# A change to a kernel

A Trainium2 kernel in Tile. Each change is traced through the code before it is run; then its result is given, and at the end why.

## The inputs

From the reference program:

~~~python
D_MODEL = 1024
BATCH = 1
SEQ = 128
DEPTH = 1
DEC_BATCH = 1
DEC_SEQ = 1024
PAST_LEN = 128
GRID_W = 64
HEAD_DIM = 64
N_HEADS_A = 8
N_KV_A = 2
N_HEADS_B = 8
N_KV_B = 2
WIDTH_A = N_HEADS_A * HEAD_DIM
WIDTH_B = N_HEADS_B * HEAD_DIM
MIX_WIDTH = WIDTH_A + WIDTH_B
KV_W_A = N_KV_A * HEAD_DIM
KV_W_B = N_KV_B * HEAD_DIM
SPLIT_SIZES = (WIDTH_A, KV_W_A, KV_W_A, WIDTH_A, WIDTH_B, KV_W_B, KV_W_B, WIDTH_B)
SPLIT_IDX = tuple(int(v) for v in np.cumsum(SPLIT_SIZES)[:-1])
IN_WIDTH = int(sum(SPLIT_SIZES))
Q_BLOCK = 128
WINDOW = 128
ROPE_THETA = 10000.0
EPS = 1e-6
NEG_INF = -1e30
kernel_name = "hybrid_parallel_gqa_window_diffusion_step"
_drawn_inputs = setup_inputs
def setup_inputs(seed: int = 0) -> dict:
    key = jax.random.key(seed)
    ks = jax.random.split(key, 20)
    f32 = jnp.float32
    nrm = lambda k, shape, s: jax.random.normal(k, shape, f32) * s
    return {
        "x_prompt": nrm(ks[0], (BATCH, SEQ, D_MODEL), 1.0),
        "x_sample": nrm(ks[1], (DEC_BATCH, DEC_SEQ, D_MODEL), 1.0),
        "cache_k_a": nrm(ks[2], (DEC_BATCH, DEPTH, PAST_LEN, N_KV_A, HEAD_DIM), 1.0),
        "cache_v_a": nrm(ks[3], (DEC_BATCH, DEPTH, PAST_LEN, N_KV_A, HEAD_DIM), 1.0),
        "cache_k_b": nrm(ks[4], (DEC_BATCH, DEPTH, PAST_LEN, N_KV_B, HEAD_DIM), 1.0),
        "cache_v_b": nrm(ks[5], (DEC_BATCH, DEPTH, PAST_LEN, N_KV_B, HEAD_DIM), 1.0),
        "c": nrm(ks[6], (DEC_BATCH, D_MODEL), 1.0),
        "c_ctx": nrm(ks[7], (D_MODEL,), 1.0),
        "w_mod": nrm(ks[8], (DEPTH, D_MODEL, 3 * D_MODEL), 0.02),
        "b_mod": nrm(ks[9], (DEPTH, 3 * D_MODEL), 0.02),
        "norm_gain": 1.0 + nrm(ks[10], (DEPTH, D_MODEL), 0.02),
        "w_in": nrm(ks[11], (DEPTH, D_MODEL, IN_WIDTH), D_MODEL ** -0.5),
        "qn_a": 1.0 + nrm(ks[12], (DEPTH, HEAD_DIM), 0.02),
        "kn_a": 1.0 + nrm(ks[13], (DEPTH, HEAD_DIM), 0.02),
        "qn_b": 1.0 + nrm(ks[14], (DEPTH, HEAD_DIM), 0.02),
        "kn_b": 1.0 + nrm(ks[15], (DEPTH, HEAD_DIM), 0.02),
        "sink_b": nrm(ks[16], (DEPTH, N_HEADS_B), 0.5),
        "w_out": nrm(ks[17], (DEPTH, MIX_WIDTH, D_MODEL), MIX_WIDTH ** -0.5),
    }
def setup_inputs(seed=0):
    import zlib
    import numpy as np
    out = dict(_drawn_inputs(seed))
    spreads = {}
    factors = {'cache_k_a': 8.0,
     'cache_v_a': 8.0,
     'cache_k_b': 7.668,
     'cache_v_b': 6.31,
     'norm_gain': 3.059,
     'qn_a': 8.0,
     'kn_a': 2.791,
     'qn_b': 8.0,
     'kn_b': 3.039,
     'sink_b': 8.0}
    for name, (base, spread) in spreads.items():
        noise = np.random.default_rng([zlib.crc32(name.encode()), seed]).standard_normal(out[name].shape)
        drawn = base * np.exp(spread * noise) if base else spread * noise
        out[name] = __import__('jax').numpy.asarray(drawn.astype(out[name].dtype))
    for name, factor in factors.items():
        out[name] = (out[name] * factor).astype(out[name].dtype)
    return out
~~~

## The kernel

This version passes the check below. Parts that the changes do not touch are left out, as marked.

~~~python
from contextlib import ExitStack
import numpy as np
import concourse.bass as bass
import concourse.tile as tile
from concourse import mybir
from concourse._compat import with_exitstack
F32 = mybir.dt.float32
F32R = mybir.dt.float32r
BF16 = mybir.dt.bfloat16
AF = mybir.ActivationFunctionType
ALU = mybir.AluOpType
AX = mybir.AxisListType
PSUM = bass.MemoryType.PSUM
DRAM = bass.MemoryType.DRAM
P = 128
D = 1024
KT = D // P
HD = 64
NT = 9
TOK = NT * P
NL = 8
GRID_W = 64
THETA = 10000.0
EPS = 1e-6
NEG = -1e30
CQ = {0: 0, 1: 1280}
# ... lines 27 to 33 stand in the diff
SPLIT_LAG = 2
# ... lines 35 to 46 stand in the diff
        e = ins.engine
        if engines is not None and e not in engines:
            continue
        if e in last:
            tc.add_manual_dep(ins, last[e].name,
                              mybir.DependencyInfo(mybir.DependencyClass.NoSync, mybir.DependencyReason.DATA),
# ... lines 53 to 66 stand in the diff
    gate_row = dram.tile([2, D], F32, name="gate_row")
    agenda = {}
    now = [0]
    def later(n, f):
        agenda.setdefault(now[0] + n, []).append(f)
    def tick():
        now[0] += 1
        for f in agenda.pop(now[0], ()):
            f()
    ps = ctx.enter_context(tc.tile_pool(name="ps", bufs=1, space=PSUM))
    BANKS = {"A": 2, "B": 2, "C": 2, "D": 1, "E": 1}
    turn = {"mm": 0, "tr": 0}
    startup, mm_tags = [True], ["BCCAAB"]
    def bank(tag, name):
        return ps.tile([P, 512], F32, tag=tag, name=name, bufs=BANKS[tag])
    def bank_mm(name):
        turn["mm"] += 1
        return bank(mm_tags[0][turn["mm"] % len(mm_tags[0])], name)
    def bank_tr(name):
        turn["tr"] += 1
        return bank("CDCE"[turn["tr"] % 4] if startup[0] else "DE"[turn["tr"] % 2], name)
    cst = ctx.enter_context(tc.tile_pool(name="cst", bufs=1))
    ident_r = cst.tile([P, P], F32R, name="ident_r")
    ident_b = cst.tile([P, P], BF16, name="ident_b")
    maskt = cst.tile([P, 2, P], BF16, name="maskt")
    sink = cst.tile([P, 8], F32, name="sink")
    nsink = cst.tile([P, 8], F32, name="nsink")
    mhalf = cst.tile([P, 8], F32, name="mhalf")
    nc.vector.memset(mhalf, -0.5)
# ... lines 96 to 102 stand in the diff
    p1 = ExitStack()
    hp = p1.enter_context(tc.tile_pool(name="hT", bufs=1))
    h_hi = hp.tile([P, KT, TOK], F32R, name="h_hi")
    h_lo = hp.tile([P, KT, TOK], F32R, name="h_lo")
    gain4 = hp.tile([P, 4, HD], F32, name="gain4")
    gsw4 = hp.tile([P, 4, HD], F32, name="gsw4")
    a_mod = hp.tile([P, KT, 2], F32, name="a_mod")
    b_col = hp.tile([P, KT, 2], F32, name="b_col")
    silc = hp.tile([P, 16], F32, name="silc")
# ... lines 112 to 114 left out
    class Weights:
        def __init__(self, cols, tag):
            self.pools = [(wrp, WRAW)] * KT
            self.cols, self.tag, self.hi, self.lo, self.raw = cols, tag, [], [], []
        def load(self):
            k = len(self.raw)
            if k == KT:
                return
            pool, bufs = self.pools[k]
            raw = pool.tile([P, 512], F32, tag="raw", name=f"raw{self.tag}_{k}", bufs=bufs)
            o = 0
            for c0, n in self.cols:
                nc.sync.dma_start(raw[:, o : o + n], w_in[P * k : P * k + P, c0 : c0 + n])
                o += n
            self.raw.append(raw)
        def load_all(self):
            for _ in range(sum(n for _, n in set(self.pools))):
                self.load()
        def split(self):
            k = len(self.hi)
            h = wp.tile([P, 512], F32R, tag="whi", name=f"whi{self.tag}_{k}")
            l = wp.tile([P, 512], F32R, tag="wlo", name=f"wlo{self.tag}_{k}")
            nc.scalar.copy(h, self.raw[k])
            eng = nc.gpsimd if self.tag in POOL_LO and k % 2 else nc.vector
            eng.tensor_tensor(l, self.raw[k], h, op=ALU.subtract)
            self.hi.append(h)
            self.lo.append(l)
            self.load()
# ... lines 143 to 179 stand in the diff
        sil2 = silc.rearrange("p (c k) -> p k c", c=2)
        sil32 = st.tile([P, KT, 32], F32, name="sil32", bufs=1)
# ... lines 182 to 190 stand in the diff
            for k in range(KT):
                a = 32 * (k % 4)
                nc.tensor.matmul(pm[a : a + 32, 0:256], sil32[:, k, :], wm[j][:, k].rearrange("p s n -> p (s n)"),
                                 start=(k < 4), stop=(k >= 4), tile_position=(0, a))
            mrows[j] = st.tile([P, 256], F32, tag="mrows", name=f"mrows{j}")
            nc.scalar.copy(mrows[j], pm[:, 0:256])
        def modulate(j):
            pm = bank_tr(f"pm{j}")
            for s in range(2):
                nc.tensor.matmul(pm[:, 2 * s : 2 * s + 2], mrows[j][:, P * s : P * s + P], sel, start=True, stop=True)
            nc.vector.tensor_scalar(a_mod[:, j, :], pm[:, 0:2], bsc1[:, j : j + 1], colt[:, 16 + j : 17 + j],
# ... lines 202 to 222 stand in the diff
            nc.vector.tensor_scalar(hf[:, :w], px[:, :w], a_mod[:, j, cond : cond + 1],
# ... lines 224 to 265 stand in the diff
            nc.vector.tensor_scalar(gain4[:, i, :], gain4[:, i, :], 0.125, None, op0=ALU.mult)
        gv = gain4.rearrange("p a (b s f) -> p (a b) s f", s=2, f=16)
        gw = gsw4.rearrange("p a (b s f) -> p (a b) s f", s=2, f=16)
        nc.vector.tensor_copy(gw[:, :, 0, :], gv[:, :, 1, :])
        nc.vector.tensor_copy(gw[:, :, 1, :], gv[:, :, 0, :])
        nc.scalar.dma_start(sink, sink_b.to_broadcast([P, 8]))
        nc.vector.tensor_scalar(nsink, sink, -1.0, None, op0=ALU.mult)
        mt32 = st.tile([P, 2, P], F32, name="mt32", bufs=1)
        nc.scalar.dma_start(mt32, k_maskt)
        nc.gpsimd.tensor_copy(maskt, mt32)
        for i in range(2):
            nc.gpsimd.memset(m_nat[i].bitcast(F32), 0.0)
            nc.vector.tensor_scalar(kl_nat[i], xn[1][:, 0:260].rearrange("p (a b) -> p a b", a=4), 0.0, 1.0,
                                    op0=ALU.mult, op1=ALU.add)
    def rope_products(pool, qn, nh, tab_c, tab_s, t, name, bufs=2):
        cb = tab_c[:, t - 1, :].unsqueeze(1).to_broadcast([P, nh, HD])
        ra = pool.tile([P, nh, HD], F32, tag="ra", name=f"ra_{name}", bufs=bufs)
        nc.gpsimd.tensor_tensor(ra, qn, cb, op=ALU.mult)
        rb = pool.tile([P, nh, HD], F32, tag="rb", name=f"rb_{name}", bufs=bufs)
# ... lines 285 to 291 left out
    def rope_tables(pool, which, wait):
        out = []
        for n, src, g in (("tcos", k_cos, gain4), ("tsin", k_sin, gsw4)):
            tab = pool.tile([P, NL, HD], F32, name=f"{n}{which}", bufs=1)
            nc.sync.dma_start(tab, src)
            later(wait, lambda tab=tab, g=g: nc.vector.tensor_tensor(
                tab, tab, g[:, which, :].unsqueeze(1).to_broadcast([P, NL, HD]), op=ALU.mult))
            out.append(tab)
        return out
    beside = [0.0, 0.0, []]
    def block(out, mm, nxt, end):
        for half in range(2):
            tick()
            for k in range(4 * half, 4 * half + 4):
                mm(k)
                if end and k >= SPLIT_LAG:
                    nxt.split()
                beside[0] += beside[1]
                while beside[0] >= 1.0 and beside[2]:
                    beside[0] -= 1.0
                    beside[2].pop(0)()
        if end:
# ... lines 314 to 340 stand in the diff
            pqv = pq.rearrange("p (h d) -> p h d", d=HD)
            v = {}
            def squares():
                sq = qt.tile([P, 8, HD], F32, tag="sq", name=f"sq{nm}")
                nc.scalar.activation(sq, pqv, AF.Square)
                ss = qt.tile([P, 8], F32, tag="ss", name=f"ss{nm}")
                nc.vector.tensor_reduce(ss, sq, axis=AX.X, op=ALU.add)
                v["r"] = rsqrt_mean(qt, ss, HD, 8, nm)
            def scale():
                qn = qt.tile([P, 8, HD], F32, tag="qn", name=f"qn{nm}")
                nc.vector.tensor_tensor(qn, pqv, v["r"].unsqueeze(2).to_broadcast([P, 8, HD]), op=ALU.mult)
                v["qn"] = qn
                if t:
                    v["rot"] = rope_products(qt, qn, 8, *tabs[m], t, nm)
            def high():
                qf = qt.tile([P, 8, HD], F32, tag="qf", name=f"qf{nm}")
                if t:
                    nc.vector.tensor_tensor(qf, *v["rot"], op=ALU.add)
# ... lines 359 to 365 stand in the diff
                nc.vector.tensor_tensor(v["qs"][:, :, 1, :], v["qf"], v["qs"][:, :, 0, :], op=ALU.subtract)
            def turned():
                qo = qt.tile([P, 1024], F32R, tag="qo", name=f"qo{nm}")
                for g in range(2):
                    ptq = bank_tr(f"pt{nm}_{g}")
                    for h in range(4):
                        nc.tensor.transpose(ptq[:, P * h : P * h + P].bitcast(F32R),
# ... lines 373 to 386 stand in the diff
                    nxt.load_all()
                    if m == 0:
# ... lines 389 to 421 stand in the diff
    khb = kv.tile([P, 2, 12, P], F32R, name="khb")
    klb = kv.tile([65, 2, 9, P], F32R, name="klb")
    khp = kv.tile([P, 4, P], F32R, name="khp")
    klp = kv.tile([65, 4, P], F32R, name="klp")
    v_hi = kv.tile([P, 2, 20, 2, HD], F32R, name="v_hi")
    v_lo = kv.tile([P, 2, 20, HD], F32R, name="v_lo")
    POS = [0, 2, 3, 5, 6, 8, 9, 11]
    with tc.tile_pool(name="kt", bufs=2) as kt:
        W_GB.pools[WRAW : WRAW + 2] = [(kt, 2)] * 2
        sg_tile.append(lambda n: kt.tile([P, 4, 2, HD], F32R, tag="kh", name=n).rearrange(
            "p a b d -> p (a b d)").bitcast(F32))
        kc = kt.tile([P, 4, HD], F32, tag="kf", name="kc")
        vc = kt.tile([P, 4, HD], F32, tag="kf", name="vc").rearrange("p (m g) d -> p m g d", m=2)
        for m in range(2):
            for b in range(0, 20, 4):
                later(4 + b // 2 + m, lambda m=m, b=b: nc.gpsimd.tensor_scalar(
                    v_hi[:, m, b : b + 4, 1, :], gain4, 0.0, 1.0, op0=ALU.mult, op1=ALU.add))
# ... lines 439 to 441 left out
        tabs = []
        for n, src in (("kcos", k_cos), ("ksin", k_sin)):
            tabs.append(kt.tile([P, NL, HD], F32, name=n, bufs=1))
            nc.sync.dma_start(tabs[-1], src)
        def put_keys(kf, blk, idx, nm, n):
# ... lines 447 to 451 left out
            def low():
                nc.vector.tensor_tensor(kl_nat[idx % 2][:, :, 0:HD], kf, v["kh"][:, :, 0, :], op=ALU.subtract)
            def turned():
# ... lines 455 to 483 left out
        def key(pk, t, idx):
            nm = f"k{t}"
            pkv = pk.rearrange("p (m s g d) -> p m s g d", m=2, s=2, g=2)
            v = {}
            def squares():
                sq = kt.tile([P, 2, 2, HD], F32, tag="sq", name=f"sq{nm}", bufs=1)
                nc.scalar.activation(sq, pkv[:, :, 0], AF.Square)
                ss = kt.tile([P, 4], F32, tag="ss", name=f"ss{nm}")
# ... lines 492 to 499 left out
            def scale():
# ... lines 501 to 509 left out
            def final():
# ... lines 511 to 517 left out
                put_keys(kf, t if t else -1, idx, nm, 0)
                tick_now()
            for d, f in ((1, squares), (3, scale), (4, final)):
                later(d, f)
        def tick_now():
            for f in agenda.pop(now[0], ()):
                f()
        put_keys(kc, 0, 0, "c", 2)
        later(1, lambda: nc.scalar.copy(v_hi[:, :, 0:2, 0, :], vc))
        later(2, lambda: nc.vector.tensor_tensor(v_lo[:, :, 0:2, :], vc, v_hi[:, :, 0:2, 0, :], op=ALU.subtract))
        order = [0] + list(range(1, NT))
        for n, t in enumerate(order):
            if n == NT - 2:
                W_GB.load_all()
# ... lines 532 to 544 stand in the diff
        t, m, g = units[i]
        qt_ = qp.tile([P, 512], F32R, tag="qt", name=f"qt{i}", bufs=4)
        nc.sync.dma_start(qt_.bitcast(F32), q_dram[t][m][:, 512 * g : 512 * g + 512])
        qtile[i] = qt_
    def max_items(i):
        t, m, g = units[i]
        out = []
        def first():
            u_mx = qp.tile([P, 4, 3], F32, tag="mx", name=f"mx{i}")
            mxtile[i] = u_mx
        def item(h, b):
            if h == 0 and b == 0:
                first()
            mx = mxtile[i]
# ... lines 559 to 566 stand in the diff
            else:
                p0 = 0 if t == 1 else POS[t - 2]
                p1_ = 12 if t == NL else POS[t] + 1
# ... lines 570 to 576 stand in the diff
            nc.sync.dma_start(qb_[0:64, :].bitcast(F32), q_dram[t][m][0:64, 512 * g : 512 * g + 512])
            qbtile[i] = qb_
            mx = mxtile.pop(i)
            mn = m_nat[i % 2]
            ex = None
            if t > 0 and m == 0:
                m4 = qp.tile([P, 4], F32, tag="m4", name=f"m4{i}")
                nc.vector.tensor_reduce(m4, mx, axis=AX.X, op=ALU.max)
            else:
                m4 = mx[:, :, 0]
            if m == 0:
                nc.vector.tensor_scalar(mn[:, :, 0], m4, -1.0, None, op0=ALU.mult)
            else:
                hs = slice(4 * g, 4 * g + 4)
                nc.vector.scalar_tensor_tensor(mn[:, :, 0], m4, -1.0, nsink[:, hs], op0=ALU.mult, op1=ALU.min)
                ex = qp.tile([P, 4], F32, tag="ex", name=f"ex{i}")
                nc.vector.tensor_tensor(ex, mn[:, :, 0], sink[:, hs], op=ALU.add)
# ... lines 594 to 597 left out
            if m == 1:
                later(1, parts)
            later(TURN + m, transpose)
        def transpose():
            mn = m_nat[i % 2]
            pt = bank("E", f"ptm{i}")
# ... lines 604 to 612 stand in the diff
    mask32 = wrp.tile([P, 512], F32, tag="raw", name="mask32")
    nc.sync.dma_start(mask32, k_mask)
    later(2, lambda: nc.vector.tensor_copy(mask, mask32))
    for i in range(EARLY):
        u_load(i)
    beside[2] += [f for i in range(EARLY) for _, f in max_items(i)]
    beside[:2] = 0.0, (len(beside[2]) + 0.5) / 64
    for _ in gb:
# ... lines 621 to 627 left out
    w3 = ctx.enter_context(tc.tile_pool(name="w3", bufs=4, side="right"))
    wo = ctx.enter_context(tc.tile_pool(name="wo", bufs=1))
# ... lines 630 to 636 left out
    w2 = ctx.enter_context(tc.tile_pool(name="w2", bufs=2, side="right"))
    wo_hi = wo.tile([P, KT, D], F32R, name="wo_hi")
    wo_lo = wo.tile([P, KT, D], F32R, name="wo_lo")
    def load_wo(i):
        n, k = divmod(i, KT)
        cs = slice(512 * n, 512 * n + 512)
        raw = w2.tile([P, 512], F32, tag="yt", name=f"wraw{k}_{n}")
# ... lines 644 to 646 left out
    def blocks(t, m, g):
# ... lines 648 to 651 left out
        for b in range(9):
# ... lines 653 to 660 left out
            out.append((kh, kl, v_hi[:, m, j], v_lo[:, m, j, :], mi))
        return out
    sgl, pvb, og = {}, {}, {}
    nsl = [0]
    outq, held, rest = [], [0], [0.0]
    def load_gate(i):
        if i < NU:
            t, m, g = units[i]
# ... lines 669 to 675 stand in the diff
        s = bank("B", f"st{i}_{b}")
        nc.tensor.matmul(s, kh, qtile[i], start=True, stop=False)
        if mi is not None:
            nc.tensor.matmul(s, ident_b, maskt[:, mi, :].unsqueeze(1).to_broadcast([P, 4, P]),
                             start=False, stop=False)
        nc.tensor.matmul(s, kl, qbtile[i][0:65, :], start=False, stop=True)
        pe = w3.tile([P, 512], F32, tag="pe", name=f"pe{i}_{b}", bufs=2)
        nc.scalar.activation(pe, s, AF.Exp)
        ph = w3.tile([P, 512], F32R, tag="ph", name=f"ph{i}_{b}")
        nsl[0] += 1
        nc.scalar.copy(ph, pe)
        pl = w3.tile([P, 512], F32R, tag="pl", name=f"pl{i}_{b}")
        if nsl[0] % 4 == 0:
            later(1, lambda: nc.vector.tensor_tensor(pl, pe, ph, op=ALU.subtract))
# ... lines 690 to 692 left out
    def values(i, b, last, blk, ph, pl):
        t, m, g = units[i]
        _, _, vh, vl, _ = blk
# ... lines 696 to 711 left out
        def gated():
            rs = v["rs"]
            nc.vector.tensor_tensor(rs, rs, sgl.pop(i).rearrange("p h n -> p (h n)"), op=ALU.mult)
            load_gate(i + 2)
            of = w2.tile([P, 2, P], F32, tag="of", name=f"of{i}")
            pvv = pv[0:64, :].rearrange("p (c s n) -> p c s n", s=2, n=P)
            srv = rs.rearrange("p (c s n) -> p c s n", s=2, n=P)
            for s in range(2):
                nc.vector.tensor_tensor(of[64 * s : 64 * s + 64], pvv[:, :, s, :], srv[:, :, s, :], op=ALU.mult)
            v["of"] = of
        def parts():
            while held[0] == NOG:
                outq.pop(0)()
            held[0] += 1
            oh = ogp.tile([P, 2, P], F32R, tag="ogh", name=f"ogh{i}")
            ol = ogp.tile([P, 2, P], F32R, tag="ogl", name=f"ogl{i}")
            nc.scalar.copy(oh, v["of"])
            og.setdefault(t, []).append((oh, ol))
            later(1, lambda: nc.vector.tensor_tensor(ol, v["of"], oh, op=ALU.subtract))
# ... lines 731 to 744 stand in the diff
                nc.sync.dma_start(yt[n], x_tile[t][:, cs])
                gt[n] = gate[:, cs]
                if t == 0:
                    gt[n] = w3.tile([P, 512], F32, tag="pe", name=f"gt{n}", bufs=2)
                    nc.sync.dma_start(gt[n], gate_row[1:2, cs].to_broadcast([P, 512]))
            oh, ol = (a[:, k % 2, :] for a in og[t][k // 2])
            a, w = ((oh, wo_hi), (oh, wo_lo), (ol, wo_hi))[p]
            nc.tensor.matmul(po[n], a, w[:, k, cs], start=(k == 0 and p == 0), stop=(k == KT - 1 and p == 2))
# ... lines 753 to 759 stand in the diff
        if last:
            return [lambda n=n, k=k, p=p: mm(n, k, p)
                    for ks in ((0, 1, 2, 3, 4, 5), (6, 7)) for n in range(2) for k in ks for p in range(3)]
        return [lambda n=n, k=k, p=p: mm(n, k, p) for n in range(2) for k in range(KT) for p in range(3)]
    slots, start = [], []
    for i in range(NU):
# ... lines 766 to 772 stand in the diff
    for i in range(NU - 1, EARLY - 1, -1):
        at = start[i] - LEAD
        for cost, f in reversed(max_items(i)):
            at = min(at, free) - cost * MAXRATE
            free = at
            plan.append((i, at, f))
    plan.reverse()
    first, seen = 0, set()
    for n, (i, at, f) in enumerate(plan):
        ends = n + 1 == len(plan) or plan[n + 1][0] != i
        load_from = start[i - 3] - 1 if i >= 4 else 0
        done_from = max(start[i - 3] - 1, (start[i - 4] + LAG + 1) * units[i - 4][1]) if i >= 4 else 0
        lo = done_from if f.__name__ == "finish" else load_from
        first = max(first, int(at), lo, 0)
        if i not in seen:
            seen.add(i)
# ... lines 789 to 792 left out
    credit, live = 0.0, []
# ... lines 794 to 818 left out
def _consts():
    f = np.float32
    inv = (f(THETA) ** (-np.arange(16, dtype=f) / f(16))).astype(f)
    tok = np.arange(NL * P)
    row = (tok // GRID_W).astype(f)
    col = (tok % GRID_W).astype(f)
    ar, ac = row[:, None] * inv[None, :], col[:, None] * inv[None, :]
    ang = np.concatenate([ar, ar, ac, ac], axis=-1).astype(np.float64)
    sign = np.concatenate([-np.ones(16), np.ones(16)] * 2)
    lay = lambda a: np.ascontiguousarray(a.astype(f).reshape(NL, P, HD).transpose(1, 0, 2))
    i = np.arange(P)
    q, k = i[:, None], i[None, :]
    prev = np.where(k >= q, 0.0, NEG).astype(f)
    nxt = np.where(k <= q, 0.0, NEG).astype(f)
    z = np.zeros((P, 2 * P), f)
    return {
        "k_ident": np.eye(P, dtype=f),
        "k_cos": lay(np.cos(ang)),
        "k_sin": lay(np.sin(ang) * sign),
# ... lines 838 to 845 stand in the diff
    import concourse.bacc as _bacc
    import concourse.tile as _tile
    from concourse import mybir as _mybir
# ... lines 849 to 854 stand in the diff
        a = _np.ascontiguousarray(a)
        arrays[f"in_{name}_dram"] = a
        args.append(nc.dram_tensor(f"in_{name}_dram", a.shape, _mybir.dt.from_np(a.dtype), kind="ExternalInput").ap())
    for i, (shape, dtype) in enumerate(_OUTS):
        dt = _mybir.dt.from_np(_np.dtype(dtype))
        args.append(nc.dram_tensor(f"out_{i}_dram", shape, dt, kind="ExternalOutput").ap())
    with _tile.TileContext(nc) as tc:
        hybrid_step(tc, *args)
    r = _run(nc, [arrays], core_ids=[0])
    return tuple(r.results[0][f"out_{i}_dram"] for i in range(len(_OUTS)))
~~~

## The check

Each version is built for the chip and then run in the instruction-level simulator with its race detector on. The run must end, and the outputs must be finite and agree with the reference within bounds. A version can fail by a data race, a semaphore race, a deadlock, NaN or inf, wrong values, a read of memory that it has not written, or a refusal by the build. The simulator fills memory that was never written with NaN and refuses most reads of bytes that still belong to an earlier tile. Tile gives a tile its slot at its first write; tiles of one tag take their slots in the order in which the code first writes them, while other ready work may be reordered; a deadlock over slots is found when the kernel is built.

## Change 1, to the kernel above

~~~diff
--- before.py
+++ after.py
@@ -27,7 +27,7 @@
 CG = {0: 768, 1: 2048}
 CKV = {0: 512, 1: 1792}
 WRAW = 3
-ORDER = [1, 2, 3, 4, 5, 6, 7, 8, 0]
+PROMPT_AT = 32
 LAG = 3
 LEAD = 5
 EARLY = 4
@@ -35,12 +35,20 @@
 WO_RATE = 2.5
 TURN = 2
 PAUSE = 4.0
+QUERY_AT = ((0, 2, 3, 4, 5), (0, 2, 3, 4, 5))
+PAD = 3
+X_FROM = 0
+PROJ_SPLIT = 2
+SECOND = 4
+QS = 4
 MAXRATE = 1.35
 LOADLEAD = 5
 OUTRATE = 2.2
-PADRATE = 5
-POOL_LO = ("ga", "kv", "gb")
-NOG = 6
+PADRATE = 3
+POOL_LO = ("ga2", "kv", "gb")
+NOG = 7
+def place(t):
+    return (t - 1) % NT
 def in_order(tc, engines=None):
     last = {}
     for ins in tc.nc.cur_bb.bb.instructions:
@@ -53,14 +61,14 @@
                               reason="in_order")
         last[e] = ins
 @with_exitstack
-def hybrid_step(ctx, tc, x_prompt, x_sample, cache_k_a, cache_v_a, cache_k_b, cache_v_b, c, c_ctx,
-                w_mod, b_mod, norm_gain, w_in, qn_a, kn_a, qn_b, kn_b, sink_b, w_out,
+def hybrid_step(ctx, tc, x_prompt, x_sample, cache_k_a, cache_v_a, cache_k_b, cache_v_b,
+                cols, w_mod_ss, w_mod_g, b_mod, w_in, qn_a, kn_a, qn_b, kn_b, sink_b, w_out,
                 k_ident, k_cos, k_sin, k_mask, k_maskt,
                 y_prompt, y_sample, new_k_a, new_v_a, new_k_b, new_v_b):
     nc = tc.nc
     x_tile = [x_prompt[0]] + [x_sample[0, P * i : P * i + P, :] for i in range(NL)]
     y_tile = [y_prompt[0]] + [y_sample[0, P * i : P * i + P, :] for i in range(NL)]
-    w_mod, w_in, w_out = w_mod[0], w_in[0], w_out[0]
+    w_in, w_out = w_in[0], w_out[0]
     dram = ctx.enter_context(tc.tile_pool(name="dram", bufs=1, space=DRAM))
     q_dram = [[dram.tile([P, 1024], F32, name=f"qd{t}_{m}") for m in range(2)] for t in range(NT)]
     g_dram = dram.tile([16 * HD, TOK], F32, name="gd")
@@ -96,7 +104,7 @@
     m_nat = [cst.tile([P, 4, 34], F32R, name=f"m_nat{i}") for i in range(2)]
     def rsqrt_mean(pool, ss, n, width, name):
         ms = pool.tile([P, width], F32, tag="ms", name=f"ms_{name}")
-        nc.gpsimd.tensor_scalar(ms, ss, 1.0 / n, EPS, op0=ALU.mult, op1=ALU.add)
+        nc.vector.tensor_scalar(ms, ss, 1.0 / n, EPS, op0=ALU.mult, op1=ALU.add)
         r = pool.tile([P, width], F32, tag="rs", name=f"rs_{name}")
         nc.gpsimd.tensor_tensor(r, ms, mhalf[:, :width], op=ALU.pow)
         return r
@@ -143,37 +151,37 @@
     W_QA = Weights([(CQ[0], 512)], "qa")
     W_QB = Weights([(CQ[1], 512)], "qb")
     W_GA = Weights([(CG[0], 512)], "ga")
+    W_GA2 = Weights([(CG[0], 512)], "ga2")
     W_KV = Weights([(CKV[0], 256), (CKV[1], 256)], "kv")
     W_GB = Weights([(CG[1], 512)], "gb")
     def project(out, w, t, k):
-        tok = slice(P * t, P * t + P)
+        tok = slice(P * place(t), P * place(t) + P)
         nc.tensor.matmul(out, h_hi[:, k, tok], w.hi[k], start=(k == 0), stop=False)
         nc.tensor.matmul(out, h_hi[:, k, tok], w.lo[k], start=False, stop=False)
         nc.tensor.matmul(out, h_lo[:, k, tok], w.hi[k], start=False, stop=(k == KT - 1))
+    def gate_products(out, w, ch, ts, k):
+        cs = slice(P * ch, P * ch + P)
+        nc.tensor.matmul(out, w.hi[k][:, cs], h_hi[:, k, ts], start=(k == 0), stop=False)
+        nc.tensor.matmul(out, w.lo[k][:, cs], h_hi[:, k, ts], start=False, stop=False)
+        nc.tensor.matmul(out, w.hi[k][:, cs], h_lo[:, k, ts], start=False, stop=(k == KT - 1))
     FIRST = [1, 2, 3, 4]
-    first_ps = {}
     with tc.tile_pool(name="st", bufs=2, side="right") as st:
         ident = st.tile([P, P], F32, name="ident", bufs=1)
         nc.sync.dma_start(ident, k_ident)
         nc.vector.tensor_copy(ident_r, ident)
         nc.vector.tensor_copy(ident_b, ident)
-        cstack = st.tile([48, P], F32, name="cstack", bufs=1)
-        nc.scalar.dma_start(cstack[0:8, :], c.rearrange("a (k p) -> (a k) p", p=P))
-        nc.scalar.dma_start(cstack[8:16, :], c_ctx.rearrange("(k p) -> k p", p=P))
-        nc.scalar.dma_start(cstack[16:24, :], norm_gain.rearrange("a (k p) -> (a k) p", p=P))
-        nc.scalar.dma_start(cstack[24:48, :], b_mod.rearrange("a (k p) -> (a k) p", p=P))
+        colt = st.tile([P, 48], F32, name="colt", bufs=1)
+        nc.sync.dma_start(colt, cols)
+        def group_sum(out, eye):
+            nc.vector.tensor_tensor(out, eye[:, 0:2], eye[:, 32:34], op=ALU.add)
+            for a in (64, 96):
+                nc.vector.tensor_tensor(out, out, eye[:, a : a + 2], op=ALU.add)
         wm = []
         def load_wm(j):
             w = st.tile([P, KT, 2, P], F32, tag="wm", name=f"wm{j}", bufs=3)
-            for s, c0 in ((0, D), (1, 0)):
-                nc.sync.dma_start(
-                    w[:, :, s, :], w_mod[:, c0 + P * j : c0 + P * j + P].rearrange("(k p) n -> p k n", p=P))
+            nc.sync.dma_start(w, w_mod_ss[j])
             wm.append(w)
         load_wm(0)
-        ptc = bank_tr("ptc")
-        nc.tensor.transpose(ptc[:, 0:48], cstack, ident[0:48, 0:48])
-        colt = st.tile([P, 48], F32, name="colt", bufs=1)
-        nc.vector.tensor_copy(colt, ptc[:, 0:48])
         nc.scalar.activation(silc, colt[:, 0:16], AF.Silu)
         bsc1 = st.tile([P, 8], F32, name="bsc1", bufs=1)
         nc.vector.tensor_scalar(bsc1, colt[:, 32:40], 1.0, None, op0=ALU.add)
@@ -182,9 +190,7 @@
         nc.gpsimd.memset(sil32, 0.0)
         nc.vector.tensor_copy(sil32[:, :, 0:2], sil2)
         sel = st.tile([P, 2], F32, name="sel", bufs=1)
-        nc.vector.tensor_tensor(sel, ident[:, 0:2], ident[:, 32:34], op=ALU.add)
-        for a in (64, 96):
-            nc.vector.tensor_tensor(sel, sel, ident[:, a : a + 2], op=ALU.add)
+        group_sum(sel, ident)
         mrows = {}
         def modulate_rows(j):
             pm = bank_tr(f"pmr{j}")
@@ -202,21 +208,22 @@
                                     op0=ALU.add, op1=ALU.mult)
             nc.vector.tensor_scalar(b_col[:, j, :], pm[:, 2:4], colt[:, 24 + j : 25 + j], None, op0=ALU.add)
         xn = {}
+        def load_x(t):
+            xn[t] = st.tile([P, D], F32, name=f"xn{t}", bufs=1)
+            nc.sync.dma_start(xn[t], x_tile[t])
         def norm(t):
-            xm = st.tile([P, D], F32, name=f"xn{t}", bufs=1)
-            nc.sync.dma_start(xm, x_tile[t])
+            xm = xn[t]
             sq = st.tile([P, D], BF16, tag="sq", name=f"sq{t}", bufs=1)
             ss = st.tile([P, 1], F32, tag="ss", name=f"ss{t}")
             nc.scalar.activation(sq, xm, AF.Square, accum_out=ss)
             r = rsqrt_mean(st, ss, D, 1, f"x{t}")
             nc.vector.tensor_scalar(xm, xm, r, None, op0=ALU.mult)
-            xn[t] = xm
         def transposed(j, t0, n, cond):
             px = bank_tr(f"px{j}_{t0}")
             for i in range(n):
                 nc.tensor.transpose(px[:, P * i : P * i + P], xn[t0 + i][:, P * j : P * j + P], ident)
             w = P * n
-            dst = slice(P * t0, P * t0 + w)
+            dst = slice(P * place(t0), P * place(t0) + w)
             nc.scalar.activation(h_hi[:, j, dst], px[:, :w], AF.Identity,
                                  scale=a_mod[:, j, cond : cond + 1], bias=b_col[:, j, cond : cond + 1])
             hf = st.tile([P, 512], F32, tag="hf", name=f"hf{j}_{t0}", bufs=3)
@@ -224,42 +231,54 @@
                                     b_col[:, j, cond : cond + 1], op0=ALU.mult, op1=ALU.add)
             nc.gpsimd.tensor_tensor(h_lo[:, j, dst], hf[:, :w], h_hi[:, j, dst], op=ALU.subtract)
         for t in FIRST:
-            norm(t)
+            load_x(t)
+        W_GA.load()
         load_wm(1)
-        W_QA.load()
+        W_GA.load()
         load_wm(2)
-        W_QA.load()
         modulate_rows(0)
         modulate(0)
-        modulate_rows(1)
+        for t in FIRST:
+            norm(t)
         rest = [t for t in list(range(1, NT)) + [0] if t not in FIRST]
         second = [x for j in range(KT) for x in ((j, 5, 4, 0), (j, 0, 1, 1))]
-        for t in FIRST:
-            first_ps[t] = bank("AABB"[t - 1], f"pq0_{t}")
+        first_ps = [bank("AABB"[ch], f"pg0_{ch}_f") for ch in range(4)]
+        def first_gates(ch, k):
+            gate_products(first_ps[ch], W_GA, ch, slice(0, 512), k)
         for j in range(KT):
-            W_QA.split()
+            W_GA.split()
             transposed(j, 1, 4, 0)
             if j + 3 < KT:
                 load_wm(j + 3)
-            if j < 5:
-                norm(rest[j])
+            if X_FROM <= j < X_FROM + 5:
+                load_x(rest[j - X_FROM])
+            if X_FROM < j <= X_FROM + 5:
+                norm(rest[j - X_FROM - 1])
             if j:
-                for t in FIRST[0:2]:
-                    project(first_ps[t], W_QA, t, j - 1)
+                for ch in range(PROJ_SPLIT):
+                    first_gates(ch, j - 1)
+            if j == 0:
+                modulate_rows(1)
             if j + 1 < KT:
                 modulate(j + 1)
             if j + 2 < KT:
                 modulate_rows(j + 2)
             if j:
-                for t in FIRST[2:4]:
-                    project(first_ps[t], W_QA, t, j - 1)
-            if j >= 5:
-                for _ in range(4):
+                for ch in range(PROJ_SPLIT, 4):
+                    first_gates(ch, j - 1)
+            if j > X_FROM + 4:
+                for _ in range(SECOND):
                     transposed(*second.pop(0))
-        for t in FIRST:
-            project(first_ps[t], W_QA, t, KT - 1)
+        W_QA.load_all()
+        while len(second) > 4:
             transposed(*second.pop(0))
+        for ch in range(4):
+            first_gates(ch, KT - 1)
+            if second:
+                transposed(*second.pop(0))
         startup[0] = False
+        for _ in range(KT):
+            W_QA.split()
         for i, g in enumerate((qn_a, kn_a, qn_b, kn_b)):
             nc.scalar.dma_start(gain4[:, i, :], g.to_broadcast([P, HD]))
         for i in (0, 2):
@@ -314,27 +333,21 @@
             for k in range(SPLIT_LAG):
                 nxt.split()
     sg_tile = []
-    def gates(w, m, nxt):
-        for ch in range(4):
-            cs = slice(P * ch, P * ch + P)
-            for b in range(3):
-                ts = slice(384 * b, 384 * b + 384)
-                pg = bank_mm(f"pg{m}_{ch}_{b}")[:, 0:384]
-                def mm(k):
-                    nc.tensor.matmul(pg, w.hi[k][:, cs], h_hi[:, k, ts], start=(k == 0), stop=False)
-                    nc.tensor.matmul(pg, w.hi[k][:, cs], h_lo[:, k, ts], start=False, stop=False)
-                    nc.tensor.matmul(pg, w.lo[k][:, cs], h_hi[:, k, ts], start=False, stop=(k == KT - 1))
-                block(pg, mm, nxt, nxt and ch == 3 and b == 2)
-                def store(pg=pg, ch=ch, b=b, ts=ts):
-                    queue = (nc.scalar, nc.sync)[m]
-                    sg = sg_tile[-1](f"sg{m}_{ch}_{b}")[:, 0:384]
-                    nc.scalar.activation(sg, pg, AF.Silu)
-                    r0 = 512 * m + P * ch
-                    queue.dma_start(g_dram[r0 : r0 + P, ts], sg)
-                later(1, store)
-                yield
+    def put_gates(pg, m, ch, ts):
+        n = ts.stop - ts.start
+        sg = sg_tile[-1](f"sg{m}_{ch}_{ts.start}")[:, 0:n]
+        nc.scalar.activation(sg, pg, AF.Silu)
+        r0 = 512 * m + P * ch
+        (nc.scalar, nc.sync)[m].dma_start(g_dram[r0 : r0 + P, ts], sg)
+    def gates(w, m, nxt, t0, n):
+        pieces = [(ch, slice(a, a + n)) for ch in range(4) for a in range(t0, TOK, n)]
+        for ch, ts in pieces:
+            pg = bank_mm(f"pg{m}_{ch}_{ts.start}")[:, 0:n]
+            block(pg, lambda k: gate_products(pg, w, ch, ts, k), nxt, nxt and (ch, ts) == pieces[-1])
+            later(1, lambda pg=pg, ch=ch, ts=ts: put_gates(pg, m, ch, ts))
+            yield
     with tc.tile_pool(name="qt", bufs=2, side="right") as qt:
-        for w in (W_QB, W_GA, W_KV):
+        for w in (W_QB, W_GA2, W_KV):
             w.pools = [(qt, KT)] * KT
         def query(pq, m, t, tabs, n=1):
             nm = f"q{m}_{t}"
@@ -359,7 +372,7 @@
                 else:
                     nc.vector.tensor_tensor(
                         qf, v["qn"], gain4[:, 2 * m, :].unsqueeze(1).to_broadcast([P, 8, HD]), op=ALU.mult)
-                qs = qt.tile([P, 8, 2, HD], F32R, tag="qs", name=f"qs{nm}", bufs=4)
+                qs = qt.tile([P, 8, 2, HD], F32R, tag="qs", name=f"qs{nm}", bufs=QS)
                 nc.scalar.copy(qs[:, :, 0, :], qf)
                 v["qf"], v["qs"] = qf, qs
             def low():
@@ -373,14 +386,16 @@
                                             v["qs"][:, 4 * g + h].rearrange("p a d -> p (a d)"), ident_r)
                     nc.scalar.copy(qo[:, 512 * g : 512 * g + 512], ptq)
                 nc.scalar.dma_start(q_dram[t][m], qo.bitcast(F32))
-            for d, f in ((0, squares), (2, scale), (3, high), (4, low), (5, turned)):
+            for d, f in zip(QUERY_AT[m], (squares, scale, high, low, turned)):
                 later(n + d, f)
+        sg_tile.append(
+            lambda n: qt.tile([P, 8, HD], F32, tag="qf", name=n).rearrange("p h d -> p (h d)"))
+        for ch in range(4):
+            later(1 + ch, lambda ch=ch: put_gates(first_ps[ch], 0, ch, slice(0, 512)))
         tabs = {0: rope_tables(qt, 0, 2)}
-        for i, t in enumerate(FIRST):
-            query(first_ps[t], 0, t, tabs, (1, 2, 4, 6)[i])
         for m in range(2):
-            w, nxt = ((W_QA, W_QB), (W_QB, W_GA))[m]
-            ts = rest if m == 0 else list(range(1, NT)) + [0]
+            w, nxt = ((W_QA, W_QB), (W_QB, W_GA2))[m]
+            ts = list(range(1, NT)) + [0]
             for t in ts:
                 pq = bank_mm(f"pq{m}_{t}")
                 if t == ts[-2]:
@@ -389,33 +404,46 @@
                         tabs[1] = rope_tables(qt, 2, 2)
                 block(pq, lambda k: project(pq, w, t, k), nxt, t == ts[-1])
                 query(pq, m, t, tabs)
-        ones = qt.tile([P, P], F32, name="ones", bufs=1)
-        nc.gpsimd.memset(ones, 1.0)
-        bg = qt.tile([P, D], F32, name="bg", bufs=1)
-        nc.sync.dma_start(bg, b_mod[:, 2 * D :].to_broadcast([P, D]))
-        gacc = [qt.tile([P, D], F32, name=f"gacc{i}", bufs=1) for i in range(2)]
-        sg_tile.append(
-            lambda n: qt.tile([P, 8, HD], F32, tag="qf", name=n).rearrange("p h d -> p (h d)"))
-        for i, _ in enumerate(gates(W_GA, 0, W_KV)):
-            if i < KT:
-                wg = qt.tile([P, D], F32, tag="wg", name=f"wg{i}")
-                nc.sync.dma_start(wg, w_mod[P * i : P * i + P, 2 * D :])
-                for a in range(2):
-                    s = silc[:, 8 * a + i : 8 * a + i + 1]
-                    if i == 0:
-                        nc.vector.tensor_scalar(gacc[a], wg, s, None, op0=ALU.mult)
-                    else:
-                        nc.vector.scalar_tensor_tensor(gacc[a], wg, s, gacc[a], op0=ALU.mult, op1=ALU.add)
-            if i == 9:
+        sil32 = qt.tile([P, KT, 32], F32, name="sil32g", bufs=1)
+        nc.gpsimd.memset(sil32, 0.0)
+        nc.vector.tensor_copy(sil32[:, :, 0:2], silc.rearrange("p (c k) -> p k c", c=2))
+        sel = qt.tile([P, 2], F32, name="selg", bufs=1)
+        group_sum(sel, ident_r.bitcast(F32))
+        flat = lambda tag, name: qt.tile([P, 8, HD], F32, tag=tag, name=name).rearrange("p h d -> p (h d)")
+        grow, gout, bg, pgate, wg = [], [], [], [], []
+        for n in range(2):
+            bg.append(flat("rb", f"bg{n}")[0:2])
+            nc.sync.dma_start(bg[n], b_mod[:, 2 * D + 512 * n : 2 * D + 512 * n + 512].to_broadcast([2, 512]))
+        def gate_rows(b):
+            for n in range(2):
+                cs = slice(512 * n, 512 * n + 512)
+                if b == 0:
+                    pgate.append(bank("DE"[n], f"pgate{n}"))
+                for i in range(4):
+                    nc.tensor.matmul(pgate[n][32 * i : 32 * i + 32], sil32[:, 4 * b + i, :], wg[b][:, i, cs],
+                                     start=(b == 0), stop=(b == 1), tile_position=(0, 32 * i))
+                if b:
+                    grow.append(flat("qn", f"grow{n}"))
+                    gout.append(flat("ra", f"gout{n}")[0:2])
+                    later(1, lambda n=n: nc.scalar.copy(grow[n], pgate[n]))
+                    later(3, lambda n=n: gate_sum(n))
+        def gate_sum(n):
+            pgs = bank_tr(f"pgs{n}")
+            nc.tensor.matmul(pgs[0:2], sel, grow[n], start=True, stop=True)
+            nc.vector.tensor_tensor(gout[n], pgs[0:2], bg[n], op=ALU.add)
+            later(1, lambda: nc.sync.dma_start(gate_row[:, 512 * n : 512 * n + 512], gout[n]))
+        def load_wg(b):
+            wg.append(qt.tile([P, 4, D], F32, tag="wg", name=f"wg{b}", bufs=1))
+            nc.sync.dma_start(wg[b], w_mod_g[512 * b : 512 * b + 512, :].rearrange("(k p) n -> p k n", p=P))
+        for i, _ in enumerate(gates(W_GA2, 0, W_KV, 512, 320)):
+            if i == 0:
+                load_wg(0)
+            if i == 3:
+                gate_rows(0)
+                load_wg(1)
                 W_KV.load_all()
-            if i == 10:
-                for a in range(2):
-                    for n in range(2):
-                        cs = slice(512 * n, 512 * n + 512)
-                        pg = bank_tr(f"pgate{a}_{n}")
-                        nc.tensor.matmul(pg, ones, gacc[a][:, cs], start=True, stop=True)
-                        nc.vector.tensor_tensor(gacc[a][:, cs], pg, bg[:, cs], op=ALU.add)
-                    later(2, lambda a=a: nc.scalar.dma_start(gate_row[a : a + 1, :], gacc[a][0:1, :]))
+            if i == 6:
+                gate_rows(1)
     kv = ctx.enter_context(tc.tile_pool(name="kv", bufs=1, side="right"))
     kha = kv.tile([P, 2, 9, P], F32R, name="kha")
     kla = kv.tile([65, 2, 9, P], F32R, name="kla")
@@ -532,13 +560,14 @@
             pk = bank_mm(f"pk{t}")
             block(pk, lambda k: project(pk, W_KV, t, k), W_GB, n == NT - 1)
             key(pk, t, n + 1)
-        gb = gates(W_GB, 1, None)
+        gb = gates(W_GB, 1, None, 0, 384)
         later(1, lambda: sg_tile.append(lambda n: wrp.tile([P, 512], F32, tag="raw", name=n)))
         mm_tags[0] = "BC"
         for _ in range(4):
             next(gb)
     qp = ctx.enter_context(tc.tile_pool(name="qp", bufs=3, side="right"))
-    units = [(t, m, g) for t in ORDER for m in range(2) for g in range(2)]
+    units = [(t, m, g) for t in range(1, NT) for m in range(2) for g in range(2)]
+    units[PROMPT_AT:PROMPT_AT] = [(0, m, g) for m in range(2) for g in range(2)]
     NU = len(units)
     qtile, qbtile, mxtile = {}, {}, {}
     def u_load(i):
@@ -559,8 +588,10 @@
             lhs = qtile[i][:, P * h : P * h + P]
             pm = bank("A", f"pmx{i}_{h}_{b}")
             if t == 0:
-                nc.tensor.matmul(pm[:, 0:P], lhs, khp[:, 2 * m + g, :], start=True, stop=True)
-                nc.vector.tensor_reduce(mx[:, h, 0:1], pm[:, 0:P], axis=AX.X, op=ALU.max)
+                for h in range(4):
+                    hs = slice(P * h, P * h + P)
+                    nc.tensor.matmul(pm[:, hs], qtile[i][:, hs], khp[:, 2 * m + g, :], start=True, stop=True)
+                nc.vector.tensor_reduce(mx[:, :, 0], pm.rearrange("p (h n) -> p h n", h=4), axis=AX.X, op=ALU.max)
             elif m == 0:
                 nc.tensor.matmul(pm[:, 0:384], lhs, kha[:, g, 3 * b : 3 * b + 3, :], start=True, stop=True)
                 nc.vector.tensor_reduce(mx[:, h, b : b + 1], pm[:, 0:384], axis=AX.X, op=ALU.max)
@@ -570,7 +601,7 @@
                 n = P * (p1_ - p0)
                 m0 = P if t == 1 else 0
                 nc.tensor.matmul(pm[:, 0:n], lhs, khb[:, g, p0:p1_, :], start=True, stop=True)
-                nc.vector.tensor_tensor_reduce(pm[:, 0:n], pm[:, 0:n], mask[:, m0 : m0 + n], 1.0, 0.0,
+                nc.vector.tensor_tensor_reduce(pm[:, 0:n], pm[:, 0:n], mask[:, m0 : m0 + n], 1.0, -3.0e38,
                                                op0=ALU.add, op1=ALU.max, accum_out=mx[:, h, 0:1])
         def finish():
             qb_ = qp.tile([98, 512], F32R, tag="qb", name=f"qb{i}", bufs=4)
@@ -604,9 +635,9 @@
             for h in range(4):
                 nc.tensor.transpose(pt[0:34, P * h : P * h + P].bitcast(F32R), mn[:, h, :], ident_r)
             nc.scalar.copy(qbtile[i][64:98, :], pt[0:34, :])
-        for h in range(4):
+        for h in range(4 if t else 1):
             for b in range(3 if (t > 0 and m == 0) else 1):
-                out.append((0.5 if t else 0.2, lambda h=h, b=b: item(h, b)))
+                out.append((0.5, lambda h=h, b=b: item(h, b)))
         out.append((0.0, finish))
         return out
     mask = qp.tile([P, 512], BF16, name="mask", bufs=1)
@@ -669,7 +700,7 @@
             sgl[i] = w2.tile([64, 4, P], F32, tag="sgl", name=f"sgl{i}")
             h0 = HD * (8 * m + 4 * g)
             nc.sync.dma_start(
-                sgl[i], g_dram[h0 : h0 + 4 * HD, P * t : P * t + P].rearrange("(h d) n -> d h n", d=HD))
+                sgl[i], g_dram[h0 : h0 + 4 * HD, P * place(t) : P * place(t) + P].rearrange("(h d) n -> d h n", d=HD))
     def scores(i, b, blk):
         t, m, g = units[i]
         kh, kl, _, _, mi = blk
@@ -731,14 +762,14 @@
         later(1, inverse)
         later(3, gated)
         later(4, parts)
-        if i % 4 == 3:
+        if (m, g) == (1, 1):
             later(6, lambda: outq.extend(out_items(t)))
     def out_items(t):
-        last = t == ORDER[-1]
+        last = t == units[-1][0]
         po, yt, gt = {}, {}, {}
         def mm(n, k, p):
             if k == 0 and p == 0:
-                po[n] = bank("A" if last and n else "D", f"po{t}_{n}")
+                po[n] = bank("A" if n and t in (units[-1][0], units[-5][0]) else "D", f"po{t}_{n}")
             cs = slice(512 * n, 512 * n + 512)
             if k == 4 and p == 0:
                 yt[n] = w2.tile([P, 512], F32, tag="yt", name=f"yt{t}_{n}")
@@ -753,7 +784,7 @@
             if n == 1 and k % 2 == 1 and p == 2:
                 held[0] -= 1
             if k == KT - 1 and p == 2:
-                rest[0] = PAUSE
+                rest[0] = PAUSE if t != units[-5][0] else 0.0
                 nc.vector.tensor_tensor(po[n], po[n], gt[n], op=ALU.mult)
                 nc.vector.tensor_tensor(yt[n], po[n], yt[n], op=ALU.add)
                 nc.sync.dma_start(y_tile[t][:, cs], yt[n])
@@ -766,7 +797,7 @@
         start.append(len(slots))
         bl = blocks(*units[i])
         slots += [(i, b, b == len(bl) - 1, blk) for b, blk in enumerate(bl)]
-        slots += [None] * (3 - len(bl))
+        slots += [None] * (PAD - len(bl))
     due = {}
     plan = []
     free = float(len(slots))
@@ -838,8 +869,13 @@
         "k_mask": np.concatenate([prev, z, nxt], axis=1),
         "k_maskt": np.ascontiguousarray(np.stack([prev.T, nxt.T], axis=1)),
     }
-_INS = ["x_prompt", "x_sample", "cache_k_a", "cache_v_a", "cache_k_b", "cache_v_b", "c", "c_ctx", "w_mod", "b_mod",
-        "norm_gain", "w_in", "qn_a", "kn_a", "qn_b", "kn_b", "sink_b", "w_out"]
+def _layout(c, c_ctx, norm_gain, b_mod, w_mod):
+    cols = np.concatenate([a.reshape(-1, P) for a in (c, c_ctx, norm_gain, b_mod)]).T
+    w = w_mod[0].reshape(KT, P, 3, KT, P)
+    ss = np.stack([w[:, :, 1], w[:, :, 0]], axis=2).transpose(3, 1, 0, 2, 4)
+    return {"cols": cols, "w_mod_ss": ss, "w_mod_g": w_mod[0][:, 2 * D :]}
+_INS = ["x_prompt", "x_sample", "cache_k_a", "cache_v_a", "cache_k_b", "cache_v_b", "cols", "w_mod_ss", "w_mod_g",
+        "b_mod", "w_in", "qn_a", "kn_a", "qn_b", "kn_b", "sink_b", "w_out"]
 _OUTS = [((1, 128, 1024), "float32"), ((1, 1024, 1024), "float32")] + [((1, 1, 128, 2, 64), "float32")] * 4
 def kernel(**inputs):
     import numpy as _np
@@ -849,6 +885,7 @@
     from concourse.bass_utils import run_bass_kernel_spmd as _run
     nc = _bacc.Bacc("TRN2", target_bir_lowering=False, num_devices=1)
     arrays, args = {}, []
+    inputs.update(_layout(**{name: _np.asarray(inputs[name]) for name in ("c", "c_ctx", "norm_gain", "b_mod", "w_mod")}))
     given = {name: inputs[name] for name in _INS}
     given.update(_consts())
     for name, a in given.items():
~~~

### Trace

1. The diff, hunk by hunk.
- Constants: `ORDER` becomes `PROMPT_AT` = 32, `NOG` 7, `POOL_LO` gains "ga2", and `place(t)` is added.
- Arguments: `cols`, `w_mod_ss`, `w_mod_g`.
- `rsqrt_mean`: `ms` moves to VectorE.
- Startup: W_GA gate products replace the query products in banks A, A, B, B; `load_x` is split from `norm`; `modulate_rows(1)` moves.
- `gates` takes `t0, n`, and `put_gates` is added.
- Query section: `first_ps` is drained by `put_gates`, all nine query tiles run per m, and W_GA2 is added.
- Gate row: PE products in banks D and E, with tiles under tags "rb", "qn", "ra", "wg".
- Attention: units built with `PROMPT_AT` in the same order, one prompt max item, max seed -3.0e38, `place` in the gate read, `po` bank choice, `rest`.
- Host: `_layout`, `_INS`.

2. Host layout. `cols` stacks 8+8+8+24 = 48 rows and transposes them to [128, 48]; `colt[:, 0:16]` is c then c_ctx, as before. `w_mod_ss` goes from [k,p,s,j,n] to [j,p,k,s,n], so `w_mod_ss[j]` is [128, 8, 2, 128] with scale at s=0, matching `wm`. `_INS` and the signature agree from `cols` to `w_out`. These bytes are right.

3. Startup. `wm` has 3 slots. At j=0 `load_wm(3)` reuses wm0, already read by `modulate_rows(0)`; at j=1 `load_wm(4)` reuses wm1, read by `modulate_rows(1)` at j=0; the last load is wm7 at j=4. W_GA starts with two raws and each split loads one more, so split 7 finds raw7. `norm` of rest[0..4] runs at j=1..5, and `transposed(0, 5, 4, 0)` is first popped at j=5 after its norms. `second` has 16 items: 12 popped at j=5,6,7 and 4 beside the last products. Is any `xn` read before its load? No: `load_x` is one trip ahead.

4. Token places: t=1..8 give 0..7, and t=0 gives (-1)%9 = 8. `transposed`, `project` and the `sgl` read all use `place`. The first gates cover columns 0..511, and pieces 512 and 832 of width 320 reach 1152. Every `g_dram` column is written.

5. Banks after startup. `first_ps` holds A, A, B, B until ticks 1 to 4. `bank_mm` gives C, C, A, A, B: the third query block follows tick 4, so `put_gates` for the A banks is already traced. The B tiles are also drained by then. This closes.

6. Gate row operands. `sil32[:, 4b+i, :]` is [128, 32] and `wg[b][:, i, cs]` is [128, 512]; outputs are quadrants 32i of one bank. The Trainium skill's PSUM page states that a zero region is the bank × the quadrants written, so the four start flags at b=0 do not clear each other. `sel` sums the four groups, giving two rows. The arithmetic is sound.

7. Slots of tag "rb". It is written through `rope_products(... bufs=2)` in qt, and now also through `bg.append(flat("rb", f"bg{n}")[0:2])` for n=0,1, each followed at once by its `nc.sync.dma_start(bg[n], ...)`. Which query ropes are traced after these DMAs? In m=1, `ts` is 1..8, 0. Let N be the tick count after the block of t=8. `query` books squares at N+1, scale at N+3, high at N+4, low at N+5, turned at N+6. The block of t=0 makes ticks N+1 and N+2 only, because `block` ticks twice. Then the loop ends and bg0 and bg1 are written.

8. The first block of `gates(W_GA2, ...)` makes tick N+3. There `scale` of q1_8 runs; t=8 is nonzero, so `rope_products` requests `rb_q1_8`. Tag "rb" has two slots. In order of first write the tiles are ..., rb_q1_6, rb_q1_7, bg0, bg1, rb_q1_8. bg0 and bg1 take both slots, and rb_q1_8 needs bg0 released.

9. Who reads bg0 last? Only `nc.vector.tensor_tensor(gout[n], pgs[0:2], bg[n], op=ALU.add)` in `gate_sum(0)`. That needs `pgs0`, made from `grow[0]`, copied from `pgate[0]`, which is complete only after `gate_rows(1)` at i==6. So bg0 lives until after piece 6 of the gates, whereas rb_q1_8 is wanted during piece 0.

10. Could the scheduler run the gate chain ahead of the stalled query and so free bg0? `pgate{n}` comes from `bank("DE"[n], ...)`, and D and E have one buffer each. `turned` of q1_8 is traced at N+6, the second tick of piece 1, and takes two `bank_tr` tiles, one D and one E by the alternation. `gate_rows(0)` is traced after piece 3. Tiles of one tag are first written in code order, so pgate0 in D comes after the q1_8 transpose in D. That transpose reads `qs`, which comes from `qf`, which adds `v["rot"]`, which includes rb_q1_8. The chain returns: rb_q1_8 waits for bg0; bg0 for gate_sum(0); that for pgate0; pgate0 for the q1_8 transpose; that for rb_q1_8. Nothing breaks the loop. The omitted lines of `rope_products` can only fill rb, whose two-buffer tile is printed.

11. Do the other borrowed tags behave the same way? `grow` ("qn") and `gout` ("ra") are first written in later ticks, after every query's tiles, so they take no slot early. Only the DMA into bg is immediate.

12. Lifetime at the close of qt. `gates(W_GA2, 0, W_KV, 512, 320)` has 4×2 = 8 pieces, i=0..7. `gate_rows(1)` at i==6 books `gate_sum` three ticks later; piece 7 makes two. The sum therefore falls in the first key block, after qt is left, with `gout` first written there. That is a second trouble; what the builder does with a closed pool's tile is not shown.

13. Attention edits. The prompt item writes four 128-column products into one bank and reduces [P, 4, 128] to [P, 4]; each is a single start/stop matmul, so cleared bits cost nothing. The seed -3.0e38 is finite and below the masked scores. `units[-5][0]` is 8, and its second half takes an A bank. These hold.

14. Ranking: the slot cycle on "rb" through banks D and E holds on every schedule and is met when slots are assigned, before any run. The closed-pool use comes behind it and rests on unshown builder behaviour. The forecast is a deadlock found at build time.

Verdict before the run: it deadlocks (chance of passing: 14 in 100).

### Result

The version deadlocked.

~~~text
DeadlockException: Deadlock detected!
Tile wg1_2076 (needed by I-2077, InstDMACopy from kernel.py::437) is waiting for a slot of tag 'wg' of pool 'qt' (bufs=1); all of that tag's slots are held by wg0_1944.
Tile rb_q1_8_1891 (needed by I-1892, InstTensorTensor from kernel.py::308) is waiting for a slot of tag 'rb' of pool 'qt' (bufs=2); all of that tag's slots are held by bg0_1881, bg1_1883.
If the tiles on a line above must be live at the same time, raise bufs= for their tag or give some of them another tag.
  line 898, in kernel: with _tile.TileContext(nc) as tc:
~~~

## Trying a fix

Steps 7 to 10 found it: rb_q1_8 waits for tag 'rb' (bufs=2), held by bg0 and bg1. The 'wg' line follows: wg0 waits on gate_rows(0), hence wg1 waits. The bias loads must follow the last rope; step 12's late sum is brought inside qt too.

~~~diff
--- before.py
+++ after.py
@@ -412,7 +412,4 @@
         flat = lambda tag, name: qt.tile([P, 8, HD], F32, tag=tag, name=name).rearrange("p h d -> p (h d)")
         grow, gout, bg, pgate, wg = [], [], [], [], []
-        for n in range(2):
-            bg.append(flat("rb", f"bg{n}")[0:2])
-            nc.sync.dma_start(bg[n], b_mod[:, 2 * D + 512 * n : 2 * D + 512 * n + 512].to_broadcast([2, 512]))
         def gate_rows(b):
             for n in range(2):
@@ -439,9 +436,12 @@
             if i == 0:
                 load_wg(0)
+                for n in range(2):
+                    bg.append(flat("rb", f"bg{n}")[0:2])
+                    nc.sync.dma_start(bg[n], b_mod[:, 2 * D + 512 * n : 2 * D + 512 * n + 512].to_broadcast([2, 512]))
             if i == 3:
                 gate_rows(0)
                 load_wg(1)
                 W_KV.load_all()
-            if i == 6:
+            if i == 5:
                 gate_rows(1)
     kv = ctx.enter_context(tc.tile_pool(name="kv", bufs=1, side="right"))
~~~

After piece 0, scale and high of q1_8 are traced, and q1_0 has no rope, so bg0 and bg1 are the last 'rb' tiles. From i == 5, pieces 6 and 7 give four ticks: grow at one, the sum at three, its DMA at four, all inside qt. D and E are free of queries by i == 3. The remaining risk is a second fault in the attention plan, with NOG at 7, or an SBUF total. Chance of passing: 82 in 100.

The patched version passed the check.

The run confirms that the build gets past the slot cycle and that the outputs agree; the patched version was not run on a chip. The patch cures the fault for the check. It gives up the start of the bias loads before piece 0 and one piece between the load of wg1 and its use. A tag of its own for `bg`, at the price of space, is another place. No run tested the `i == 5` hunk alone.

## Why change 1 failed

The rule is Tile's: tiles of one tag get their slots in the order in which the code first writes them, and a held slot frees only after its last access. Before the change only ropes used `rb` in qt, and each of those tiles was read within a few ticks by its own query. No reader of such a tile depended on a tile queued behind it.

On a chip. The build stops while the instructions are being ordered, so no program exists and nothing reaches a chip.

The trace in hindsight. Steps 7 to 10 decided it: the tick count puts `scale` of q1_8 behind the bg DMAs, and the single D and E banks close the loop. Step 10 leaves out the `wg` wait that the message also prints: wg1 needs the slot of wg0, which `gate_rows(0)` must release.

Step 1 is false in "`POOL_LO` gains "ga2"": "ga2" replaces "ga", so the low halves of W_GA all go to VectorE. This does not affect the finding.

The late `gate_sum` of step 12 was never judged: the first build stopped at the cycle, and the patched version no longer has it. With `gate_rows(1)` at `i == 5`, the sum falls on the first tick of piece 7 and the DMA to `gate_row` on the second. Whether the later sum would have failed stays open.

To carry over. When a change borrows an existing tag for a long-lived tile, list the tag's first writes in tick order, deferred `later` work included, and check that the borrowed tile's last reader does not depend, directly, through the slots of other banks or tags, or through an engine order such as `in_order` fixes, on a tile queued behind it.
